# A change to a kernel

A Trainium2 kernel in raw Bass. Each change is traced through the code before it is run; then its result is given, and at the end why.

## The inputs

From the reference program:

~~~python
D_MODEL = 1024
BATCH = 1
SEQ = 1024
DEPTH = 1
DEC_BATCH = 1
DEC_SEQ = 32
PAST_LEN = 512
CHUNK = 64
N_META = 16
D_RG = 1024
N_RG_HEADS = 16
RG_HEAD_DIM = D_RG // N_RG_HEADS
RG_CONV = 4
RG_C = 8.0
D_CV = 1024
CV_CONV = 31
D_MIX = D_RG + D_CV
D_IN = 2 * D_RG + 3 * D_CV
EPS = 1e-6
kernel_name = 'hymba_rglru_conformer_stream_step'
_drawn_inputs = setup_inputs
def setup_inputs(seed: int = 0) -> dict:
    key = jax.random.key(seed)
    ks = jax.random.split(key, 24)
    f32 = jnp.float32
    nrm = lambda k, s, sc: jax.random.normal(k, s, f32) * sc
    u = jax.random.uniform(ks[12], (DEPTH, D_RG), f32, 0.9, 0.999)
    a0 = u ** (1.0 / RG_C)
    lam = jnp.log(a0) - jnp.log1p(-a0)
    return {
        'x_prompt': nrm(ks[0], (BATCH, SEQ, D_MODEL), 1.0),
        'x_sample': nrm(ks[1], (DEC_BATCH, DEC_SEQ, D_MODEL), 1.0),
        'state_rg_h': nrm(ks[2], (DEPTH, DEC_BATCH, D_RG), 0.5),
        'state_rg_conv': nrm(ks[3], (DEPTH, DEC_BATCH, RG_CONV - 1, D_RG), 1.0),
        'state_cv_conv': nrm(ks[4], (DEPTH, DEC_BATCH, CV_CONV - 1, D_CV), 0.5),
        'meta_tokens': nrm(ks[5], (N_META, D_MODEL), 1.0),
        'pre_norm_g': 1.0 + nrm(ks[6], (DEPTH, D_MODEL), 0.02),
        'w_in': nrm(ks[7], (DEPTH, D_MODEL, D_IN), D_MODEL ** -0.5),
        'rg_conv_w': nrm(ks[8], (DEPTH, RG_CONV, D_RG), RG_CONV ** -0.5),
        'rg_conv_b': nrm(ks[9], (DEPTH, D_RG), 0.02),
        'rg_wa': nrm(ks[10], (DEPTH, N_RG_HEADS, RG_HEAD_DIM, RG_HEAD_DIM), RG_HEAD_DIM ** -0.5),
        'rg_ba': nrm(ks[11], (DEPTH, D_RG), 0.02),
        'rg_wx': nrm(ks[13], (DEPTH, N_RG_HEADS, RG_HEAD_DIM, RG_HEAD_DIM), RG_HEAD_DIM ** -0.5),
        'rg_bx': nrm(ks[14], (DEPTH, D_RG), 0.02),
        'rg_lambda': lam,
        'cv_conv_w': nrm(ks[15], (DEPTH, CV_CONV, D_CV), CV_CONV ** -0.5),
        'cv_conv_b': nrm(ks[16], (DEPTH, D_CV), 0.02),
        'cv_ln_g': 1.0 + nrm(ks[17], (DEPTH, D_CV), 0.02),
        'cv_ln_b': nrm(ks[18], (DEPTH, D_CV), 0.02),
        'cv_w_pw2': nrm(ks[19], (DEPTH, D_CV, D_CV), D_CV ** -0.5),
        'cv_b_pw2': nrm(ks[20], (DEPTH, D_CV), 0.02),
        'w_out': nrm(ks[21], (DEPTH, D_MIX, D_MODEL), D_MIX ** -0.5),
        'post_norm_g': 1.0 + nrm(ks[22], (DEPTH, D_MODEL), 0.02),
    }
def setup_inputs(seed=0):
    import zlib
    import numpy as np
    out = dict(_drawn_inputs(seed))
    spreads = {}
    factors = {'rg_ba': 8.0,
     'rg_bx': 8.0,
     'cv_conv_b': 2.737,
     'cv_ln_g': 4.788,
     'cv_ln_b': 5.623,
     'cv_b_pw2': 3.459,
     'post_norm_g': 3.99}
    for name, (base, spread) in spreads.items():
        noise = np.random.default_rng([zlib.crc32(name.encode()), seed]).standard_normal(out[name].shape)
        drawn = base * np.exp(spread * noise) if base else spread * noise
        out[name] = __import__('jax').numpy.asarray(drawn.astype(out[name].dtype))
    for name, factor in factors.items():
        out[name] = (out[name] * factor).astype(out[name].dtype)
    return out
~~~

## The kernel

This version passes the check below. Parts that the changes do not touch are left out, as marked.

~~~python
from contextlib import ExitStack
import numpy as np
import concourse.bass as bass
from concourse import mybir
from concourse.alu_op_type import AluOpType as ALU
F32 = mybir.dt.float32
F32R = mybir.dt.float32r
ACT = mybir.ActivationFunctionType
P = 128
D = 1024
KT = D // P
META, SEQ, DEC = 16, 1024, 32
T = META + SEQ + DEC
TO = SEQ + DEC
EPS = 1e-6
XCH = [(0, 358), (358, 358), (716, 356)]
OCH = 352
assert sum(n for _, n in XCH) == T and 3 * OCH == TO
# ... lines 19 to 22 left out
R_CH = R_LEN // 3
# ... lines 24 to 64 left out
    return i * 30 + (15 * c0 + 3)
N_IN = NS * KT
N_PW = N_IN
N_OUT = N_IN + KT
LATE_PW, LATE_OUT = 0, KT
SQ_SLOT = [0, 1, 2, 3, 1, 4, 3, 2]
SQ_POOL = [(0, 1, 2), (2, 3, 4), (0, 2, 4)]
SQ_DVE = [(1, 4, 6), (3, 2, 8), (1, 3, 8), (0, 1, 8)]
DER_STEPS = 22
RTAPS_AT = [(0, 26), (2, 4), (3, 11), (4, 15), (5, 15), (6, 15), None]
SCAN_AT = [(1, 26), (3, 4), (4, 7), (5, 7), (6, 7), (7, 7), None]
PRODUCTS = [((0, 0), ALU.add, (0, 1)), ((0, 1), ALU.subtract, (1, 1)), ((1, 1), None, None),
            ((0, 0), ALU.add, (1, 1)), ((1, 0), ALU.add, (1, 1)), ((0, 0), None, None),
            ((1, 0), ALU.subtract, (0, 0))]
HT = KT // 2
STEPS = len(PRODUCTS) * HT
TH = TO // 2
TC = TH // 2
N_STAGE = 5
BLOCKS, FIRST_BLOCK = [], []
for _s in range(STEPS):
    FIRST_BLOCK.append(len(BLOCKS))
    _a, _op, _b = PRODUCTS[_s // HT]
    BLOCKS.append((_s, 0, _a))
    if _op is not None:
        BLOCKS.append((_s, 1, _b))
FINAL = 3 * HT
PAIRED = STEPS - 2
CHUNK_A, CHUNK_B = (2 * P, TH - 2 * P), (0, 2 * P)
def weight_sums(s):
    return sum(PRODUCTS[u // HT][1] is not None for u in range(s + 1))
def copies(s):
    return sum(u // HT in (0, 2, 3) for u in range(s + 1))
# ... lines 98 to 104 stand in the diff
def build(nc, x_prompt, x_sample, state_rg_h, state_rg_conv, state_cv_conv, meta_tokens, pre_norm_g,
          w_in, rg_conv_w, rg_conv_b, rg_wa, rg_ba, rg_wx, rg_bx, rg_lambda, cv_conv_w, cv_conv_b,
          cv_ln_g, cv_ln_b, cv_w_pw2, cv_b_pw2, w_out, post_norm_g,
          y_prompt, y_sample, rg_h_p, rg_c_p, cv_c_p, rg_h_s, rg_c_s, cv_c_s):
    top = [(nc.sbuf_base + 31) // 32 * 32]
    def take(nbytes):
        at = top[0]
        top[0] = at + (nbytes + 31) // 32 * 32
        assert top[0] <= nc.sbuf_usable_end, (top[0], nc.sbuf_usable_end)
        return at
    def at(name, shape, dt, offset):
        return nc.alloc_sbuf_tensor_at(name, [P] + shape, dt, offset=offset)
    def new(name, shape, dt=F32):
        return at(name, shape, dt, take(4 * int(np.prod(shape))))
    act_hi_at = top[0]
    act_hi = new("act_hi", [KT, T], F32R)
    act_lo = new("act_lo", [KT, T], F32R)
    conv_at = take(4 * KT * C_LEN)
    conv_out = at("conv_out", [KT, C_LEN], F32, conv_at)
    wstage_at = take(2 * 4 * D)
    wstage = at("wstage", [2, KT, P], F32, wstage_at)
    w_hi = new("w_hi", [2, KT, P], F32R)
    w_lo = new("w_lo", [2, KT, P], F32R)
    w2_at = take(2 * 4 * D)
    w2_hi = at("w2_hi", [KT, P], F32R, w2_at)
    w2_lo = at("w2_lo", [KT, P], F32R, w2_at + 4 * D)
    par = new("par", [KT, PARQ])
    ident = new("ident", [P])
    mean_w = new("mean_w", [P])
    eps_col = new("eps_col", [1])
    one_col = new("one_col", [1])
    WHI = [w_hi[:, 0], w_hi[:, 1], w2_hi[:, :, :]]
    WLO = [w_lo[:, 0], w_lo[:, 1], w2_lo[:, :, :]]
# ... lines 138 to 184 left out
    silu_l = at("silu_l", [2, TO], F32, cv_bufs)
    state_rows = at("state_rows", [D], F32, rstd_at)
    assert arena + 4 * KT * TO <= cv_bufs
    yr = at("yr", [KT, TO], F32, arena)
# ... lines 189 to 199 left out
    def y_cv(k, h):
        return conv_out[:, k, h * TH:(h + 1) * TH]
    def y_r(k, h):
        return yr[:, k, h * TH:(h + 1) * TH]
    def c_half(e, h):
        return c_out[:, e, h * TH:(h + 1) * TH]
    def b_of(p, k):
        if p == 1:
            return c_half(HT + k // 2, k % 2)
        return [y_r(k, 1), None, y_r(k, 0), y_r(k, 0), y_cv(k, 0), y_r(k, 1), y_cv(k, 1)][p]
    def b_hi(p, k):
        return (act_hi, act_lo)[p % 2][:, k, 0:TH]
    def b_lo(p, k):
        return (act_hi, act_lo)[p % 2][:, k, TH:2 * TH]
    ssq = [y_r(0, 0), y_r(1, 0)]
    o_small = [yr[0:16, 2:4, 0:512], yr[0:16, 4:6, 0:512]]
    X_HOME = [yr[:, 2 * i:2 * i + 2, TH:TH + 512] for i in range(4)] + [yr[0:16, 6:8, 0:512]]
# ... lines 217 to 224 left out
    silu_spill = nc.dram_tensor("silu_spill", [KT, P, TO], F32, kind="Internal").ap()
    yr_spill = nc.dram_tensor("yr_spill", [KT, P, TO], F32, kind="Internal").ap()
    ctx = ExitStack()
    with ctx:
        def sem(name):
            return ctx.enter_context(nc.semaphore(name))
# ... lines 231 to 279 left out
        a_done = sem("a_done")
        a2_done = sem("a2_done")
        ix_done = sem("ix_done")
        q_done = sem("q_done")
        i_raised = sem("i_raised")
        a2_raised = sem("a2_raised")
        root_done = sem("root_done")
        b_done = sem("b_done")
        h_done = sem("h_done")
        y_done = sem("y_done")
        cv_saved = sem("cv_saved")
        rg_saved = sem("rg_saved")
        h_saved = sem("h_saved")
        csummed = sem("csummed")
        st_read = sem("st_read")
        sgc_out = sem("sgc_out")
        yr_out = sem("yr_out")
        mean_done = sem("mean_done")
        centred = sem("centred")
        squared = sem("squared")
        sq_used = sem("sq_used")
        sq_paired = sem("sq_paired")
        sq_added = sem("sq_added")
        csum_ahead = sem("csum_ahead")
        ln_rstd = sem("ln_rstd")
        z_done = sem("z_done")
        ln_silu = sem("ln_silu")
        v_hi = sem("v_hi")
        v_lo = sem("v_lo")
        v_used = sem("v_used")
        st_turned = sem("st_turned")
        st_rows = sem("st_rows")
        st_out = sem("st_out")
# ... lines 313 to 322 stand in the diff
        oproj = sem("oproj")
        c_copied = sem("c_copied")
        c_added = sem("c_added")
        o_scaled = sem("o_scaled")
        c_set = sem("c_set")
        last_set = sem("last_set")
        o_sq = sem("o_sq")
        o_ssq = sem("o_ssq")
        ss_done = sem("ss_done")
        o_turned = sem("o_turned")
        o_placed = sem("o_placed")
        ss_root = sem("ss_root")
        ss_rs = sem("ss_rs")
        last_sqd = sem("last_sqd")
        y_ready = sem("y_ready")
        xr_loaded = [sem(f"xr_loaded{j}") for j in range(3)]
        y_stored = sem("y_stored")
        w_in_v = w_in.rearrange("d (k p) e -> p (d k) e", p=P)
        w_pw_v = cv_w_pw2.rearrange("d (k p) e -> p (d k) e", p=P)
        w_out_v = w_out.rearrange("d (h k p) e -> p (d h k) e", h=2, p=P)
        xp_v = x_prompt.rearrange("b t d -> (b t) d")
        xs_v = x_sample.rearrange("b t d -> (b t) d")
        first = P - META
        x_tiles = [[(0, meta_tokens, 0, META), (META, xp_v, 0, first)]]
        for t in range(1, 8):
            x_tiles.append([(0, xp_v, first + (t - 1) * P, P)])
        x_tiles.append([(0, xp_v, SEQ - META, META), (META, xs_v, 0, DEC)])
        x_rows = [P] * 8 + [META + DEC]
        NX = len(x_tiles)
        x_dmas = [len(t) for t in x_tiles]
        assert first + 7 * P == SEQ - META
        def x_landed(t):
            return 16 * sum(x_dmas[u] for u in range(t % 4, t + 1, 4))
# ... lines 356 to 361 left out
        def _(sp):
# ... lines 363 to 389 left out
            def load_next(i, c0, k, cols):
                sp.wait_ge(w_los, w_number(i, c0, k) - 2)
                after_reg_wait()
                load_w(w_stage(c0, k), cols)
            def spill_silu(c):
                sp.wait_ge(gc_read, 2 * c + 2)
                after_reg_wait()
                sp.dma_start(silu_spill[bass.ds(c, 1)], silu_gc[:, :]).then_inc(sgc_out, 16)
            def spill_y(c):
                sp.wait_ge(y_done, 2 * c + 2)
                after_reg_wait()
                sp.dma_start(yr_spill[bass.ds(c, 1)], y_rg[:, :]).then_inc(yr_out, 16)
            def loop_loads(i, c0, fst=False, last=False):
# ... lines 403 to 407 left out
                if last:
                    load_next(i, c0, W_GC + 1, w_in_cols("gr", c))
                    load_next(i, c0, W_GC + 2, w_in_cols("x", c + 1))
                    spill_y(c - 1)
                    load_next(i, c0, W_GC + 3, w_in_cols("gc", c + 1))
                else:
                    load_next(i, c0, W_GC + 1, w_in_cols("g", c + 2))
                    load_next(i, c0, W_GC + 2, w_in_cols("v", c + 2))
                    if not fst:
                        spill_y(c - 1)
                    load_next(i, c0, W_GC + 3, w_in_cols("gr", c))
            loop_loads(0, 0, fst=True)
            with sp.Fori(0, 2) as i:
                loop_loads(i, 1)
                loop_loads(i, 2)
            loop_loads(0, 5)
            loop_loads(0, 6, last=True)
            spill_silu(KT - 2)
            sp.wait_ge(w_los, N_IN - 2)
            load_w(1, w_in_cols("gr", KT - 1))
            sp.wait_ge(w_los, N_IN - 1)
            load_w(0, w_pw_v[:, :, 0:P])
            sp.wait_ge(w_los, N_IN)
            load_w(1, w_pw_v[:, :, P:2 * P])
            spill_y(KT - 2)
            spill_silu(KT - 1)
            sp.wait_ge(sgc_out, 16 * KT)
            sp.wait_ge(ln_rstd, 3)
            for h in range(2):
                sp.dma_start(silu_l[:, h], silu_spill[h]).then_inc(silu_loaded[h], 16)
            sp.wait_ge(late_los, LATE_PW + 1)
            load_w(0, w_pw_v[:, :, 2 * P:3 * P])
            sp.wait_ge(late_los, LATE_PW + 2)
            load_w(1, w_pw_v[:, :, 3 * P:4 * P])
            with sp.Fori(0, 2) as p:
                for h in range(2):
                    sp.wait_ge(yc, p * 2 + h + 1)
                    after_reg_wait()
                    sp.dma_start(silu_l[:, h], silu_spill[bass.ds(p * 2 + h + 2, 1)])\
                        .then_inc(silu_loaded[h], 16)
# ... lines 448 to 460 stand in the diff
                    if i < 2:
                        sp.wait_ge(late_los, LATE_PW + 7 + i)
                    elif i < 4:
                        sp.wait_ge(pw, 6)
                    else:
                        sp.wait_ge(st_out, 16 * 6)
                else:
                    u, was_second, _ = BLOCKS[i - N_STAGE]
                    if was_second:
                        sp.wait_ge(wo_added, weight_sums(u))
                    else:
                        sp.wait_ge(late_los, LATE_OUT + u + 1)
# ... lines 473 to 478 stand in the diff
                        ((0, prompt, c0, n), (n, sample, c0 + n - SEQ, rows - n)) if m > 0]
            def load_residual(j):
                for i, (c0, rows) in enumerate(OUT_TILES[j]):
# ... lines 482 to 489 stand in the diff
            sp.wait_ge(oproj, 6 * HT)
            load_residual(1)
            load_residual(2)
            stores = 0
            for j, tiles in enumerate(OUT_TILES):
                for i, (c0, rows) in enumerate(tiles):
                    n = TILE_BASE[j] + i
                    if j < 2:
                        sp.wait_ge(y_ready, n + 1)
                        for r, dst, r0, m in token_rows(y_prompt[0], y_sample[0], c0, rows):
                            sp.dma_start(dst[r0:r0 + m, :].rearrange("t (a n) -> t a n", a=2),
                                         X_HOME[n][r:r + m]).then_inc(y_stored, 16)
                            stores += 1
                    else:
                        for a in range(2):
                            sp.wait_ge(y_ready, TILE_BASE[2] + 2 * i + a + 1)
                            sp.dma_start(y_prompt[0][c0:c0 + rows, a * 512:(a + 1) * 512],
                                         X_HOME[n][0:rows, a]).then_inc(y_stored, 16)
                            stores += 1
            sp.wait_ge(y_stored, 16 * stores)
        @block.gpsimd
        def _(pool):
            pool.memset(ones[0:1, :], 1.0).then_inc(ones_set, 1)
            pool.memset(ident[:, :], 0.0).then_inc(consts, 1)
            pool.memset(mean_w[:, :], 1.0 / D).then_inc(consts, 1)
            pool.memset(eps_col[:, :], EPS).then_inc(consts, 1)
            pool.memset(one_col[:, :], 1.0).then_inc(consts, 1)
            pool.wait_ge(consts, 4)
            pool.affine_select(out=ident[:, :], in_=ident[:, :], compare_op=ALU.not_equal, fill=1.0,
                               base=0, pattern=[[-1, P]], channel_multiplier=1).then_inc(consts, 1)
            TT = pool.tensor_tensor
            def take_wait():
                pool.sem_inc(pool_steps, 1)
# ... lines 523 to 525 left out
            def add_one(d):
                pool.wait_ge(g_read, 2 * d + 2)
                take_wait()
                pool.tensor_scalar(tanh_g[:, :], tanh_g[:, :], 1.0, None, ALU.add).then_inc(one_added, 1)
# ... lines 530 to 559 left out
            def sum_channels(k):
# ... lines 561 to 564 left out
                TT(total, total, conv_out[:, bass.ds(k, 1), :], ALU.add).then_inc(csummed, 1)
            def lo_of(i, c0, k, slot):
                w_lo_part(slot, w_stage(c0, k), w_number(i, c0, k))
            def tile(c, fst=False, last=False):
# ... lines 569 to 576 left out
                else:
# ... lines 578 to 588 left out
                    if c == 2:
                        pool.wait_ge(conv_done, 2)
                        TT(csum[:, :], conv_out[:, 0, :], conv_out[:, 1, :], ALU.add).then_inc(csummed, 1)
                    elif c > 2:
                        sum_channels(c - 1)
                lo_of(0, c, W_NEXT_G, WSLOT["gr" if last else "g"])
                if last:
                    for k in range(1, RW):
# ... lines 597 to 599 left out
                        TT(rg_x[:, :], rg_x[:, :], r_product(k), ALU.add).then_inc(rtaps, 1)
# ... lines 601 to 610 left out
            for b in range(2):
                pool.dma_start(bx_row[:, :, b], bx_src[:, :, 1 - b]).then_inc(par_loaded, 16)
            for m, w in enumerate((rg_wa, rg_wx)):
                for b in range(2):
                    pool.dma_start(gate_w[64 * b:64 * b + 64, (m + b) % 2],
                                   w[0].rearrange("(c b) i j -> b i c j", b=2)[b]).then_inc(gatew_loaded, 16)
            w_lo_part(1, 1, 2)
            pool.wait_ge(par_turned, 1)
            pool.memset(rg_in[:, 0:RPAD], 0.0).then_inc(pads, 1)
            pool.memset(rg_in[:, R_SAMPLE_IN + DEC:R_IN + 1], 0.0).then_inc(pads, 1)
            pool.memset(cv_in[:, :, 0:CPAD], 0.0).then_inc(pads, 1)
            pool.wait_ge(pads, 3)
            w_lo_part(0, 0, 3)
            tile(0, fst=True)
            for c in range(1, 6):
                tile(c)
            tile(6, last=True)
            w_lo_part(WSLOT["x"], 1, N_IN - 2)
            w_lo_part(WSLOT["gc"], 0, N_IN - 1)
            sum_channels(KT - 2)
            w_lo_part(WSLOT["gr"], 1, N_IN)
            for n, (a, b, squares) in enumerate(SQ_POOL):
                pool.wait_ge(squared, squares)
                pool.wait_ge(sq_paired, n)
                TT(sqs[:, a, :], sqs[:, a, :], sqs[:, b, :], ALU.add).then_inc(sq_paired, 1)
            rg_low(KT - 1)
            y_part(KT - 1, 2 * KT + 1)
            def weight_sum(s):
                i, op = FIRST_BLOCK[s], PRODUCTS[s // HT][1]
                if op is not None:
                    for b in (i, i + 1):
                        pool.wait_ge(wo_loaded[b % N_STAGE], 16 * (b // N_STAGE + 1))
                    TT(OUT_STAGE[i % N_STAGE], OUT_STAGE[i % N_STAGE], OUT_STAGE[(i + 1) % N_STAGE], op)\
# ... lines 644 to 656 stand in the diff
                    TT(b_of(3, k), y_cv(k, 0), y_r(k, 1), ALU.add).then_inc(b_sum, 1)
                elif p == 5:
                    pool.wait_ge(b_sum, b_sums(3) + k + 1)
                    TT(b_of(5, k), y_cv(k, 1), y_r(k, 1), ALU.subtract).then_inc(b_sum, 1)
                elif p == 6:
# ... lines 662 to 676 stand in the diff
        @block.tensor
        def _(pe):
            def product(out, wh, wl, xh, xl, start, stop):
                pe.matmul(out, wh, xh, start=start, stop=False)
                pe.matmul(out, wh, xl, start=False, stop=False)
                return pe.matmul(out, wl, xh, start=False, stop=stop)
            def chunk(s, j, bank=None, between={}):
                bank = BANK[s][j] if bank is None else bank
                c0, n = (META + j * OCH, OCH) if s in ("gr", "gc") else XCH[j]
                w = WSLOT[s]
                for k in range(KT):
                    mm = product(ps[:, bank, 0:n], WHI[w][:, k], WLO[w][:, k],
                                 act_hi[:, k, c0:c0 + n], act_lo[:, k, c0:c0 + n], k == 0, k == KT - 1)
                    if k in between:
                        turn_x(between[k])
                mm.then_inc(proj, 1)
            def turn_x(t):
                rows = x_rows[t]
                pe.wait_ge(x_normed, t + 1)
                if t >= 5:
                    pe.wait_ge(x_lo, t - 1)
                elif t >= 3:
                    pe.wait_ge(x_lo, t - 2)
                for k in range(KT):
                    mm = pe.transpose(ps[:, X_BANK[t] + k // 4, k % 4 * P:k % 4 * P + rows],
                                      x_norm[0:rows, t % 3, k * P:(k + 1) * P], ident[0:rows, 0:rows])
                mm.then_inc(x_turned, 1)
            def gate_chunk(j, banks):
                cols = slice(j * R_CH, (j + 1) * R_CH)
                for n, (w, x) in enumerate(((gate_h, rg_xh), (gate_h, rg_xl), (gate_l, rg_xh))):
                    for head, bank in enumerate(banks):
                        r = slice(64 * head, 64 * head + 64)
                        mm = pe.matmul(ps[:, bank, 0:R_CH], w[r, :, :].rearrange("p m a -> p (m a)"), x[r, cols],
# ... lines 710 to 842 left out
            def pw_product(e, k, j):
                cols = slice(j * OCH, (j + 1) * OCH)
                hi, lo = (v0_hi[:, cols], v0_lo[:, cols]) if k == 0 else (act_hi[:, k, cols], act_lo[:, k, cols])
# ... lines 846 to 865 left out
            for e in range(2, KT):
                if e == KT - 1:
# ... lines 868 to 870 left out
                    pe.wait_ge(h_saved, 2 * KT)
# ... lines 872 to 876 left out
                pe.wait_ge(yc, e - 1)
# ... lines 878 to 885 left out
            def step_product(s, k, c0, n, bank):
                buf = (act_hi, act_lo)[s // HT % 2]
                return product(ps[:, bank, 0:n], WHI[s % 2][:, k], WLO[s % 2][:, k], buf[:, k, c0:c0 + n],
                               buf[:, k, TH + c0:TH + c0 + n], k == 0, k == KT - 1)
            def bank_free(s):
# ... lines 891 to 893 left out
                elif s == 1:
                    pe.wait_ge(yc, KT - 1)
                elif u // HT in (0, 2):
                    pe.wait_ge(c_copied, copies(u))
                elif u // HT == 1:
# ... lines 899 to 901 left out
            def turn_half(s):
# ... lines 903 to 905 left out
                if f == 0:
                    pe.wait_ge(yc, KT)
# ... lines 908 to 912 left out
                pe.transpose(ps[0:16, 5, 0:P], row[:, 4 * P:TH], ident[:, :]).then_inc(o_turned, 1)
# ... lines 914 to 946 left out
            half = STEPS - FINAL - 2
            c_a = [c_half(e, 1)[:, CHUNK_A[0]:TH] for e in (KT - 2, KT - 1)]
# ... lines 949 to 953 left out
            def sums_6a():
                pe.wait_ge(o_ssq, half + 1)
                pe.wait_ge(ss_root, 5)
                sums(1, ssq[1][:, CHUNK_A[0]:TH], True, False)
# ... lines 958 to 983 left out
        def _(act):
# ... lines 985 to 1097 left out
            def gates_chunk(c, b, j, banks):
                cols = slice(j * R_CH, (j + 1) * R_CH)
                for head, bank in enumerate(banks):
                    own, other = slice(64 * head, 64 * head + 64), slice(64 - 64 * head, 128 - 64 * head)
                    act.wait_ge(gates, 6 * c + 2 * j + head + 1)
                    A(ra[own, cols], ps[own, bank, 0:R_CH], ACT.Tanh, scale=0.5,
                      bias=par_rg[own, b, Q_BA:Q_BA + 1])
                    A(rd[own, cols], ps[other, bank, 0:R_CH], ACT.Tanh, scale=0.5,
                      bias=par_rg[other, b, Q_BX:Q_BX + 1]).then_inc(gates_read, 1)
            def decay(c, b, fst):
                act.wait_ge(gates_read, 6 * c + 6)
                if not fst:
                    act.wait_ge(h_saved, 2 * c)
# ... lines 1111 to 1128 left out
            def save_h(c):
                act.wait_ge(h_done, 2 * c + 2)
                for o, i in ((O_HP, META + SEQ - 1), (O_HS, R_SAMPLE + DEC - 1)):
                    A(states[:, c, o:o + 1], rb[:, i:i + 1], ACT.Copy).then_inc(h_saved, 1)
# ... lines 1133 to 1137 left out
            def silu_gr(n, banks, c):
                act.wait_ge(proj, n + 2)
                if not (isinstance(c, int) and c == 0):
                    act.wait_ge(yr_out, c * 16)
# ... lines 1142 to 1145 left out
            def tile(i, c0, fst=False, last=False):
# ... lines 1147 to 1189 left out
                if last:
                    for k in range(1, RW):
                        if k == 1:
                            act.wait_ge(conv_done, c + 1)
                        elif k == 3:
# ... lines 1195 to 1272 left out
            def last_silu(j):
                act.wait_ge(proj, n + 10 + j)
                act.wait_ge(yr_out, 16 * c)
# ... lines 1276 to 1303 left out
            act.wait_ge(h_done, 2 * c)
            act.wait_ge(b_done, c)
            gates_chunk(c, 1, 0, TAIL_GATE_BANK)
            for j in (1, 2):
                act.wait_ge(pw, j + 2)
                pw_weight(j + 4)
                gates_chunk(c, 1, j, TAIL_GATE_BANK)
            decay(c, 1, False)
            root(c)
            act.wait_ge(pw, KT - 3)
            pw_weight(KT - 1)
            act.wait_ge(st_turned, 1)
            for i in range(2):
                A(state_rows[0:NOUT, i * 512:(i + 1) * 512], ps[0:NOUT, i, :], ACT.Copy)\
                    .then_inc(st_rows, 1)
            def out_high(s):
                i = FIRST_BLOCK[s]
                if PRODUCTS[s // HT][1] is None:
                    act.wait_ge(wo_loaded[i % N_STAGE], 16 * (i // N_STAGE + 1))
                else:
                    act.wait_ge(wo_added, weight_sums(s))
                if s < 2:
                    act.wait_ge(pw, KT - 1 + s)
                else:
                    act.wait_ge(oproj, s - 1)
                A(WHI[s % 2], OUT_STAGE[i % N_STAGE], ACT.Copy).then_inc(w_his, 1)
            def operand_high(p, k):
                if p < 2:
                    if k < KT - 1:
                        act.wait_ge(v_used, k + 1)
                    else:
                        act.wait_ge(pw, KT)
                elif k < KT - 1:
# ... lines 1337 to 1343 stand in the diff
                p, i = divmod(s + 1, HT)
                if p + 1 < len(PRODUCTS):
                    for k in (2 * i, 2 * i + 1):
                        operand_high(p + 1, k)
            def two(row):
                return row.rearrange("p (j n) -> p j n", j=2)
            def place_half(f, e, h):
                act.wait_ge(o_turned, f + 1)
                if f == 0:
                    act.wait_ge(b_low, 4 * KT)
                A(c_half(e, h)[:, 0:4 * P], ps[:, 4, 0:4 * P], ACT.Copy)
                A(o_small[h][:, e // 4, e % 4 * P:(e % 4 + 1) * P], ps[0:16, 5, 0:P], ACT.Copy).then_inc(o_placed, 1)
            def place_a(e, bank):
                A(c_half(e, 1)[:, 2 * P:4 * P], ps[:, bank, 0:2 * P], ACT.Copy)
                A(o_small[1][:, e // 4, e % 4 * P:(e % 4 + 1) * P], ps[0:16, bank, 2 * P:3 * P], ACT.Copy)\
                    .then_inc(o_placed, 1)
            def roots(j):
                act.wait_ge(ss_done, j + 1)
                n, whole = TILE_BASE[j], sum(rows == P for c0, rows in OUT_TILES[j])
                A(rs_o[:, 0, n:n + whole], ps[:, 7, 0:whole], ACT.Sqrt, bias=eps_col[:, :]).then_inc(ss_root, whole)
# ... lines 1364 to 1370 stand in the diff
            out_high(1)
            act.preload_act_table(ACT.Sqrt)
            next_operand_high(-1)
            for s in range(PAIRED):
                p, ei = divmod(s, HT)
                out_high(s + 2)
                act.wait_ge(oproj, s + 1)
                got = ps[:, 2 * (s % 2):2 * (s % 2) + 2, 0:TC]
                if p > 0:
                    act.wait_ge(c_added, additions(s))
                if p == 0:
                    act.wait_ge(yc, KT)
                    A(two(c_half(ei, 1)), got, ACT.Copy).then_inc(c_copied, 1)
                elif p == 2:
                    act.wait_ge(b_low, 2 * KT)
                    A(two(c_half(HT + ei, 0)), got, ACT.Copy).then_inc(c_copied, 1)
                elif p == 3:
                    A(two(c_half(HT + ei, 1)), got, ACT.Copy).then_inc(c_copied, 1)
                if s >= FINAL:
                    f, e, h = s - FINAL, ei + (p in (4, 6)) * HT, p // 5
                    if p == 3:
                        act.wait_ge(c_copied, copies(s))
                    A(got, two(c_half(e, h)), ACT.Square).then_inc(o_sq, 1)
                    act.wait_ge(o_sq, f + 1)
                    A(c_half(e, h), c_half(e, h), ACT.Copy, scale=par[:, e, P_PG:P_PG + 1]).then_inc(o_scaled, 1)
                next_operand_high(s)
                if s == 5 * HT:
                    roots(0)
                if s == 6 * HT:
                    act.wait_ge(c_added, additions(6 * HT - 1))
                    A(c_scaled, c_half(KT - 1, 1)[:, 0:CHUNK_B[1]], ACT.Copy, scale=par[:, KT - 1, P_PG:P_PG + 1])\
                        .then_inc(c_set, 1)
                if s >= FINAL:
# ... lines 1404 to 1428 left out
        def _(dve):
# ... lines 1430 to 1475 left out
            chain(TS(s, z, 2.0, None, ALU.add))
# ... lines 1477 to 1480 left out
            for d in (15, 13, 11, 9, 7, 5, 3):
                chain(STT(out=poly, in0=poly, scalar=1.0 / d, in1=s2, op0=ALU.add, op1=ALU.mult))
            chain(STT(out=poly, in0=poly, scalar=1.0, in1=s, op0=ALU.add, op1=ALU.mult))
            chain(TS(neg, neg, 0.0, None, ALU.max))
            chain(TS(neg, neg, 0.5, None, ALU.mult))
            chain(TT(poly, poly, neg, ALU.add))
# ... lines 1487 to 1493 left out
            def tap(d, b, k):
# ... lines 1495 to 1497 left out
                if k == 0:
                    TS(acc, src, w, par_cv[:, b, P_CB:P_CB + 1], ALU.mult, ALU.add).then_inc(taps, 1)
                elif k < CPAD:
                    STT(out=acc, in0=src, scalar=w, in1=acc, op0=ALU.mult,
                        op1=ALU.add).then_inc(taps, 1)
                else:
                    STT(out=conv_out[:, bass.ds(d, 1), :].rearrange("p a n -> p (a n)"), in0=src, scalar=w,
                        in1=acc, op0=ALU.mult, op1=ALU.add).then_inc(conv_done, 1)
# ... lines 1506 to 1519 left out
            def rtap(c, b, k):
# ... lines 1521 to 1524 left out
                STT(out=rg_x[:, :], in0=rg_in[:, k:k + R_LEN], scalar=par_rg[:, b, P_RW + k:P_RW + k + 1],
                    in1=rg_x[:, :], op0=ALU.mult, op1=ALU.add).then_inc(rtaps, 1)
# ... lines 1527 to 1529 left out
            def scan(c, b):
                dve.wait_ge(b_done, c + 1)
                dve.tensor_tensor_scan(rb[:, 0:META + SEQ], ra[:, 0:META + SEQ], rc[:, 0:META + SEQ], 0.0,
                                       ALU.mult, ALU.add).then_inc(h_done, 1)
                dve.tensor_tensor_scan(rb[:, R_SAMPLE:R_SAMPLE + DEC], ra[:, R_SAMPLE:R_SAMPLE + DEC],
                                       rc[:, R_SAMPLE:R_SAMPLE + DEC], par_rg[:, b, P_H0:P_H0 + 1],
                                       ALU.mult, ALU.add).then_inc(h_done, 1)
            def save_h(c):
                dve.wait_ge(h_done, 2 * c + 2)
                for o, i in ((O_HP, META + SEQ - 1), (O_HS, R_SAMPLE + DEC - 1)):
                    dve.tensor_copy(states[:, bass.ds(c, 1), o:o + 1],
                                    rb[:, i:i + 1].rearrange("p (a n) -> p a n", a=1)).then_inc(h_saved, 1)
# ... lines 1542 to 1546 left out
            def ix_part(c):
                dve.wait_ge(gates_read, 6 * c + 6)
                STT(out=rd[:, :], in0=rd[:, :], scalar=1.0, in1=rg_x[:, :], op0=ALU.add,
                    op1=ALU.mult).then_inc(ix_done, 1)
            def q_part(c):
                dve.wait_ge(a2_done, c + 1)
                dve.wait_ge(ix_done, c + 1)
                STT(out=rc[:, :], in0=rc[:, :], scalar=1.0, in1=rb[:, :], op0=ALU.add,
# ... lines 1555 to 1562 left out
            def conv(d):
# ... lines 1564 to 1566 left out
                for k in range(3, CW):
                    rg_steps(d, k)
                    if d == KT - 1 and k == CPAD:
                        dve.wait_ge(csummed, KT - 2)
                        STT(out=csum[:, :], in0=cv_in[:, b, META + k:META + k + C_LEN],
                            scalar=par_cv[:, b, Q_CW + k:Q_CW + k + 1], in1=csum[:, :], op0=ALU.mult,
                            op1=ALU.add).then_inc(csum_ahead, 1)
                    tap(d, b, k)
            def first_input(o, n, t, bank):
                return STT(out=cv_in[:, 0, o:o + n], in0=tanh_g[:, t:t + n], scalar=1.0, in1=bank,
                           op0=ALU.add, op1=ALU.mult)
# ... lines 1578 to 1581 left out
            STT(out=cv_in[:, 0, CPAD:CPAD + 716].rearrange("p (j n) -> p j n", j=2),
                in0=tanh_g[:, 0:716].rearrange("p (j n) -> p j n", j=2), scalar=1.0, in1=ps[:, vb[0]:vb[0] + 2, 0:358],
                op0=ALU.add, op1=ALU.mult).then_inc(v_copied, 3)
# ... lines 1585 to 1594 left out
            TT(csum[:, :], csum[:, :], acc, ALU.add).then_inc(csummed, 1)
# ... lines 1596 to 1601 left out
            for n, (p, q, squares) in enumerate(SQ_DVE):
# ... lines 1603 to 1610 left out
                TT(sqs[:, p, :], sqs[:, p, :], sqs[:, q, :], ALU.add).then_inc(sq_added, 1)
# ... lines 1612 to 1636 left out
            def pw_out(k):
                h = k % 2
                dve.wait_ge(pw, k + 1)
                dve.wait_ge(silu_loaded[h], k // 2 * 16 + 16)
                STT(out=conv_out[:, k:k + 1, 0:TO].rearrange("p a (j n) -> p (a j) n", j=3),
                    in0=ps[:, PW_BANK[h]:PW_BANK[h] + 3, 0:OCH], scalar=par[:, k, P_B2:P_B2 + 1],
                    in1=silu_l[:, h].rearrange("p (j n) -> p j n", j=3), op0=ALU.add,
                    op1=ALU.mult).then_inc(yc, 1)
# ... lines 1645 to 1666 left out
            def operand_low(p, k):
                dve.wait_ge(b_high, p * KT + k + 1)
                TT(b_lo(p, k), b_of(p, k), b_hi(p, k), ALU.subtract).then_inc(b_low, 1)
            def next_operand_low(s):
                p, i = divmod(s + 1, HT)
                if p + 1 < len(PRODUCTS):
                    for k in (2 * i, 2 * i + 1):
                        operand_low(p + 1, k)
            def two(row):
                return row.rearrange("p (j n) -> p j n", j=2)
            def add_product(s, got):
# ... lines 1678 to 1682 left out
                elif p in (2, 3):
                    dve.wait_ge(c_added, additions(s - HT))
                    TT(two(c_half(ei, 0)), two(c_half(ei, 0)), got, ALU.add).then_inc(c_added, 1)
                elif p == 4:
                    dve.wait_ge(c_copied, copies(s))
                    TT(two(c_half(lower, 0)), two(c_half(lower, 0)), got, ALU.add).then_inc(c_added, 1)
                    TT(two(c_half(lower, 1)), two(c_half(lower, 1)), got, ALU.subtract).then_inc(c_added, 1)
                elif p == 5:
                    dve.wait_ge(c_added, additions(s - HT))
                    TT(two(c_half(ei, 1)), two(c_half(ei, 1)), got, ALU.add).then_inc(c_added, 1)
                    TT(two(c_half(lower, 1)), two(c_half(lower, 1)), got, ALU.add).then_inc(c_added, 1)
                elif p == 6:
                    dve.wait_ge(c_added, additions(s - HT))
                    TT(two(c_half(lower, 1)), two(c_half(lower, 1)), got, ALU.add).then_inc(c_added, 1)
            def add_squares(s, got):
                f, h = s - FINAL, s // HT // 5
                dve.wait_ge(o_sq, f + 1)
                if f % KT == 0:
                    dve.tensor_copy(two(ssq[h]), got).then_inc(o_ssq, 1)
                else:
                    dve.wait_ge(o_ssq, f)
                    TT(two(ssq[h]), two(ssq[h]), got, ALU.add).then_inc(o_ssq, 1)
            def rstd(j):
                n, whole = TILE_BASE[j], sum(rows == P for c0, rows in OUT_TILES[j])
                dve.wait_ge(ss_root, n + len(OUT_TILES[j]))
                dve.reciprocal(rs_o[:, 1, n:n + whole], rs_o[:, 0, n:n + whole]).then_inc(ss_rs, 1)
                if j < 2:
                    dve.reciprocal(rs_o[0:16, 1, n + whole:n + whole + 1],
                                   rs_o[0:16, 0, n + whole:n + whole + 1]).then_inc(ss_rs, 1)
            def y_out(j, i, a0=0, a1=2):
                n, (c0, rows) = TILE_BASE[j] + i, OUT_TILES[j][i]
                x = X_HOME[n][0:rows, a0:a1]
                if rows < P:
                    o = o_small[min(j, 1)]
                else:
                    x = x.rearrange("p a (b n) -> p a b n", b=4)
# ... lines 1719 to 1728 stand in the diff
                dve.wait_ge(oproj, s + 1)
                add_product(s, got)
                out_low(s + 2)
# ... lines 1732 to 1744 stand in the diff
                dve.wait_ge(oproj, PAIRED + i)
                dve.wait_ge(c_added, n0)
                row = c_half(e, 1)[:, c0:c0 + n]
                TT(row, row, ps[:, bank, 0:n], ALU.add).then_inc(c_added, 1)
            def add_chunk_squares(c0, n, bank, i):
                dve.wait_ge(o_sq, half + i)
                dve.wait_ge(o_ssq, half)
                part = ssq[1][:, c0:c0 + n]
                TT(part, part, ps[:, bank, 0:n], ALU.add).then_inc(o_ssq, 1)
            add_chunk(KT - 2, *CHUNK_A, 0, 1)
            add_chunk_squares(*CHUNK_A, 0, 1)
            add_chunk(KT - 1, *CHUNK_A, 2, 2)
            add_chunk(KT - 2, *CHUNK_B, 1, 3)
            add_chunk_squares(*CHUNK_B, 1, 2)
            rstd(1)
            dve.wait_ge(ss_rs, 4)
            dve.wait_ge(o_placed, half + 2)
            dve.wait_ge(xr_loaded[1], 16 * 4)
            y_out(1, 0)
            dve.wait_ge(oproj, PAIRED + 4)
            dve.wait_ge(c_set, 1)
            STT(out=o_last, in0=ps[:, 3, 0:CHUNK_B[1]], scalar=par[:, KT - 1, P_PG:P_PG + 1], in1=c_scaled,
                op0=ALU.mult, op1=ALU.add).then_inc(last_set, 1)
            add_chunk(KT - 1, *CHUNK_B, 3, 4)
            y_out(1, 1)
            y_out(1, 2)
            dve.wait_ge(o_turned, half + 4)
            dve.wait_ge(last_sqd, 2)
            dve.tensor_copy(c_half(KT - 1, 1)[:, 0:2 * P], ps[:, 5, 0:2 * P]).then_inc(o_placed, 1)
            rstd(2)
            dve.wait_ge(ss_rs, 5)
            dve.wait_ge(o_placed, half + 4)
            dve.wait_ge(xr_loaded[2], 16 * 2)
            for i in range(2):
                for a in range(2):
                    y_out(2, i, a, a + 1)
# ... lines 1781 to 1799 left out
~~~

## The check

Each version is built for the chip and then run in the instruction-level simulator with its race detector on. The run must end, and the outputs must be finite and agree with the reference within bounds. A version can fail by a data race, a semaphore race, a deadlock, NaN or inf, wrong values, a read of memory that it has not written, or a refusal by the build. The simulator fills memory that was never written with NaN and refuses most reads of bytes that still belong to an earlier tile.

## Change 1, to the kernel above

~~~diff
--- before.py
+++ after.py
@@ -98,7 +98,7 @@
 def additions(s):
     return sum((0, 1, 1, 1, 2, 2, 1)[u // HT] for u in range(s + 1))
 def b_sums(p):
-    return KT * sum(q in (1, 2, 3, 5, 6) for q in range(p))
+    return sum(KT // 2 if q == 1 else KT for q in range(p) if q in (1, 2, 3, 5, 6))
 OUT_TILES = [[(0, P), (P, P), (2 * P, P), (3 * P, P), (4 * P, 16)],
              [(TH + 2 * P, P), (TH + 3 * P, P), (TH + 4 * P, 16)], [(TH, P), (TH + P, P)]]
 TILE_BASE = [0, 5, 8]
@@ -313,10 +313,11 @@
         silu_loaded = [sem("silu_loaded0"), sem("silu_loaded1")]
         pw = sem("pw")
         yc = sem("yc")
-        yr_in = sem("yr_in")
+        yr_in = [sem("yr_in0"), sem("yr_in1")]
         wo_loaded = [sem(f"wo_loaded{i}") for i in range(N_STAGE)]
         wo_added = sem("wo_added")
         b_sum = sem("b_sum")
+        b_sum_v = sem("b_sum_v")
         b_high = sem("b_high")
         b_low = sem("b_low")
         b_used = sem("b_used")
@@ -448,13 +449,6 @@
                     sp.wait_ge(late_los, p * 2 + LATE_PW + 3 + h)
                     after_reg_wait()
                     load_w(h, w_pw_v[:, :, bass.ds(p * (2 * P) + (h + 4) * P, P)])
-            spill_y(KT - 1)
-            sp.wait_ge(yr_out, 16 * KT)
-            sp.wait_ge(h_saved, 2 * KT)
-            sp.dma_start(yr[:, :, :], yr_spill.rearrange("k p t -> p k t")).then_inc(yr_in, 16)
-            for h in range(2):
-                sp.wait_ge(yc, 4 + h + 1)
-                sp.dma_start(silu_l[:, h], silu_spill[6 + h]).then_inc(silu_loaded[h], 16)
             def load_out(i):
                 s, second, (m, h) = BLOCKS[i]
                 if i < N_STAGE:
@@ -473,6 +467,23 @@
                 e = m * HT + s % HT
                 sp.dma_start(OUT_STAGE[i % N_STAGE], w_out_v[:, (1 - h) * KT:(2 - h) * KT, e * P:(e + 1) * P])\
                     .then_inc(wo_loaded[i % N_STAGE], 16)
+            def load_silu(h):
+                sp.wait_ge(yc, 4 + h + 1)
+                sp.dma_start(silu_l[:, h], silu_spill[6 + h]).then_inc(silu_loaded[h], 16)
+            def load_yr(h):
+                cols = slice(h * TH, (h + 1) * TH)
+                sp.dma_start(yr[:, :, cols], yr_spill[:, :, cols].rearrange("k p t -> p k t")).then_inc(yr_in[h], 16)
+            load_out(0)
+            load_silu(0)
+            load_out(1)
+            spill_y(KT - 1)
+            sp.wait_ge(yr_out, 16 * KT)
+            sp.wait_ge(h_saved, 2 * KT)
+            load_yr(1)
+            load_silu(1)
+            load_out(2)
+            load_out(3)
+            load_yr(0)
             def token_rows(prompt, sample, c0, rows):
                 n = min(max(SEQ - c0, 0), rows)
                 return [(r, src, r0, m) for r, src, r0, m in
@@ -482,8 +493,8 @@
                     for r, src, r0, m in token_rows(xp_v, xs_v, c0, rows):
                         sp.dma_start(X_HOME[TILE_BASE[j] + i][r:r + m],
                                      src[r0:r0 + m, :].rearrange("t (a n) -> t a n", a=2)).then_inc(xr_loaded[j], 16)
-            for i in range(len(BLOCKS)):
-                if BLOCKS[i][0] == 5 * HT + 1 and BLOCKS[i][1] == 0:
+            for i in range(4, len(BLOCKS)):
+                if BLOCKS[i][:2] == (6 * HT + 2, 0):
                     sp.wait_ge(b_low, 6 * KT)
                     load_residual(0)
                 load_out(i)
@@ -644,13 +655,20 @@
                         .then_inc(wo_added, 1)
             def operand_sum(p, k):
                 if p == 1:
+                    if k % 2 == 1:
+                        return
                     if k == 0:
-                        pool.wait_ge(yr_in, 16)
+                        pool.wait_ge(yr_in[0], 16)
+                        pool.wait_ge(yr_in[1], 16)
                         pool.wait_ge(pw, KT)
                         pool.wait_ge(yc, KT)
+                        pool.wait_ge(st_out, 16 * 6)
                     TT(b_of(1, k), y_r(k, 0), y_r(k, 1), ALU.add).then_inc(b_sum, 1)
                 elif p == 2:
-                    pool.wait_ge(b_sum, b_sums(1) + k + 1)
+                    if k % 2 == 0:
+                        pool.wait_ge(b_sum, k // 2 + 1)
+                    else:
+                        pool.wait_ge(b_sum_v, k // 2 + 1)
                     TT(b_of(2, k), y_r(k, 0), y_cv(k, 0), ALU.subtract).then_inc(b_sum, 1)
                 elif p == 3:
                     pool.wait_ge(b_low, 2 * KT + k + 1)
@@ -662,15 +680,15 @@
                     pool.wait_ge(b_sum, b_sums(5) + k + 1)
                     TT(b_of(6, k), y_cv(k, 0), y_cv(k, 1), ALU.add).then_inc(b_sum, 1)
             weight_sum(0)
-            weight_sum(1)
             pool.wait_ge(st_rows, 2)
             for dst, row, n in ((rg_h_p[0], O_HP, 1), (rg_h_s[0], O_HS, 1), (rg_c_p[0, 0], O_RP, RPAD),
                                 (rg_c_s[0, 0], O_RS, RPAD), (cv_c_p[0, 0], O_CP, CPAD),
                                 (cv_c_s[0, 0], O_CS, CPAD)):
                 pool.dma_start(dst, state_rows[row:row + n, :]).then_inc(st_out, 16)
+            weight_sum(1)
             for s in range(STEPS):
-                if s >= 2:
-                    weight_sum(s)
+                if s + 2 < STEPS:
+                    weight_sum(s + 2)
                 for k in (2 * (s % HT), 2 * (s % HT) + 1):
                     operand_sum(s // HT + 1, k)
             pool.wait_ge(st_out, 16 * 6)
@@ -1337,7 +1355,9 @@
                     act.wait_ge(b_used, (p - 2) * (KT - 1) + k + 1)
                 else:
                     act.wait_ge(oproj, (p - 1) * HT)
-                if p in (1, 2, 3, 5, 6):
+                if p == 1:
+                    act.wait_ge((b_sum, b_sum_v)[k % 2], k // 2 + 1)
+                elif p in (2, 3, 5, 6):
                     act.wait_ge(b_sum, b_sums(p) + k + 1)
                 A(b_hi(p, k), b_of(p, k), ACT.Copy).then_inc(b_high, 1)
             def next_operand_high(s):
@@ -1364,7 +1384,7 @@
                 if j < 2:
                     A(rs_o[0:16, 0, n + whole:n + whole + 1], ps[0:16, 7, whole:whole + 1], ACT.Sqrt,
                       bias=eps_col[0:16, :]).then_inc(ss_root, 1)
-            act.wait_ge(yr_in, 16)
+            act.wait_ge(yr_in[1], 16)
             out_high(0)
             for k in range(KT):
                 operand_high(0, k)
@@ -1719,10 +1739,16 @@
                     o = c_out[:, 4 * a0:4 * a1, c0:c0 + P].rearrange("p (a b) n -> p a b n", b=4)
                 STT(out=x, in0=o, scalar=rs_o[0:rows, 1, n:n + 1], in1=x, op0=ALU.mult, op1=ALU.add).then_inc(y_ready, 1)
             out_low(0)
-            for k in range(KT):
+            for k in range(KT - 1):
                 operand_low(0, k)
             pw_out(KT - 1)
+            operand_low(0, KT - 1)
             out_low(1)
+            dve.wait_ge(yr_in[0], 16)
+            dve.wait_ge(yc, KT)
+            dve.wait_ge(st_out, 16 * 6)
+            for k in range(1, KT, 2):
+                TT(b_of(1, k), y_r(k, 0), y_r(k, 1), ALU.add).then_inc(b_sum_v, 1)
             next_operand_low(-1)
             for s in range(PAIRED):
                 got = ps[:, 2 * (s % 2):2 * (s % 2) + 2, 0:TC]
@@ -1732,13 +1758,13 @@
                 if s >= FINAL:
                     add_squares(s, got)
                 next_operand_low(s)
-                if s == 5 * HT + 1:
+                if s == 5 * HT + 2:
                     dve.wait_ge(o_placed, KT)
                     dve.wait_ge(xr_loaded[0], 16 * 5)
                     rstd(0)
                     dve.wait_ge(ss_rs, 2)
-                if s > 5 * HT:
-                    y_out(0, s - 5 * HT - 1)
+                for i in {5 * HT + 2: (0,), 5 * HT + 3: (1, 2), 6 * HT: (3,), 6 * HT + 1: (4,)}.get(s, ()):
+                    y_out(0, i)
             half = PAIRED - FINAL
             n0 = additions(PAIRED - 1)
             def add_chunk(e, c0, n, bank, i):
~~~

### Trace

1. Hunks in order.
 - `b_sums`: operand 1 now counts 4 instead of 8.
 - Semaphores: `yr_in` becomes a pair, `b_sum_v` is new.
 - SP: the block that spilled `y_rg`, loaded `yr` and loaded silu 6 and 7 goes. The new order is block 0, silu 6, block 1, spill, `yr` half 1, silu 7, blocks 2 and 3, `yr` half 0.
 - SP loop: starts at block 4; `load_residual(0)` moves from step 21 to step 26.
 - Pool: odd k of operand 1 dropped, `st_out` waits added, state DMAs put before `weight_sum(1)`, weight sums run two steps ahead.
 - ACT: waits on `b_sum`/`b_sum_v` by parity, and on `yr_in[1]` only.
 - DVE: `operand_low(0, 7)` after `pw_out(7)`, four odd sums into `c_out`, `y_out(0, …)` rescheduled to steps 22 to 25.

2. Removed waits on SP. The old block held `spill_y(KT - 1)`, `yr_out` 128, `h_saved` 16, and `yc` 5 and 6. All reappear. `load_yr(1)` stands after `yr_out` 128 and `h_saved` 16, and `load_yr(0)` is later still, so both overwrite the arena under the old guards. Each half increments its own semaphore once by 16, so a wait for 16 means the full half has landed.

3. Can SP now stall the pointwise stage? `load_out(0)` waits `late_los` 7, the low part of pointwise weight 6, before silu 6 is loaded. `pw_out(6)` needs silu 6, but it also needs `pw` 7, whose product needs weight 6's low part. That part therefore cannot depend on `pw_out(6)`. Weight 6 was loaded in the p = 1 trip of the `Fori`, and ACT converts it after `pw` 4. `load_silu(0)` then waits `yc` 5, fed by silu 4 from the same loop.

4. `load_out(1)` waits `late_los` 8, weight 7. I take it that ACT raises it after `act.wait_ge(pw, KT - 3)`, which is `pw` 5. `pw_out(7)` needs `pw` 8, hence this low part already, so silu 7 is not needed for it. `spill_y(7)` needs `y_done` 16 from `y_part(KT - 1, …)`, issued by the Pool before `weight_sum(0)`. No cycle is seen here.

5. Memory of blocks 0 and 1: the stage addresses are left out. Their guards, `late_los` 7 and 8, match weights 6 and 7 in `load_w` slots 0 and 1. The guards are unchanged, so only the implied later waits moved. Blocks 2 and 3 still follow `yr_out`, `h_saved` and `yc` 6 on SP.

6. DVE start. `operand_low(0, 0)` needs `b_high` 1, so ACT's `yr_in[1]` and `out_high(0)`, which needs `wo_added` 1 from blocks 0 and 1. All were issued on SP before `load_silu(1)`, or need nothing from `pw_out(7)`. `pw_out(7)` then needs silu 7, whose SP predecessors are closed in step 4. `operand_low(0, 7)` needs `b_high` 8; ACT waits only `pw` 8 for it. `out_low(1)` needs `wo_added` 2, from blocks 2 and 3. `b_low` still rises in k order.

7. Who writes the bytes of the odd sums? `b_of(1, k)` for k = 1, 3, 5, 7 is `c_half(4..7, 1)`. The reads are `y_r(k, 0)` after `yr_in[0]`, and `y_r(k, 1)` after `yr_in[1]` by way of ACT's `b_high`, which the DVE has waited for. So both halves are ordered, although the DVE names only one of them.

8. May `c_out` still hold something live? Its address is left out. Formerly the Pool wrote it after `pw` 8 and `yc` 8, and k ≥ 4 also after `weight_sum(2)`, whose block 4 waited `st_out` 96. The DVE writes k = 5 and 7 earlier than that, but with `dve.wait_ge(st_out, 16 * 6)`, `yc` 8, and `pw` 8 through `pw_out(7)`. `out_low(0)` and `out_low(1)` precede on that queue. The printed lines leave no lost guard. Those six DMAs wait `st_rows` 2, which ACT gives before `out_high(0)`; the DVE does not feed them at this point.

9. Operand 1 consumers. Odd k on ACT: `b_sum_v` ≥ k // 2 + 1, so k = 1 waits 1 and k = 7 waits 4. Even k = 6 waits `b_sum` 4. The Pool's operand 2 overwrites `y_r(k, 0)`; it waits `b_sum` k // 2 + 1 for even k and `b_sum_v` for odd, covering the sum that read it.

10. Counts: `b_sums(2)` = 4, `b_sums(3)` = 12, `b_sums(5)` = 20, `b_sums(6)` = 28. Operand 3 on ACT waits 13 to 20; operand 5 on the Pool also waits 13 to 20, after operand 3 read `y_r(k, 1)`; operand 6 on the Pool waits 21 to 28, after operand 5 read `y_cv(k, 1)`. The increments total 4, 12, 20, 28, 36. These agree.

11. Do weight sums two ahead deadlock? At trip 0, `weight_sum(2)` takes blocks 4 and 5: `st_out` 96, then `late_los` `LATE_OUT + 1`, which is `out_low(0)`. At trip 1, blocks 6 and 7 need `wo_added` 1 and `out_low(1)`. In the two-block products trip s needs `out_low(s)`, done in DVE trip s − 2. Before that the DVE needs `next_operand_low(s - 3)`, fed by Pool trip s − 2, already past.

12. Middle and end: `weight_sum(14)` at trip 12 takes blocks 24 and 25, reusing 19 and 20, so `out_low(12)`. `weight_sum(27)` at trip 25 takes 46 and 47, reusing 41 (a second, `wo_added`) and 42, so `out_low(25)`. `weight_sum(13)` and `weight_sum(25)` need only `out_low(10)` and `out_low(22)`. ACT's `out_high(s + 2)` finds its sum issued in Pool trip s. The chain moves forward.

13. `load_residual(0)` stands before block 44 (step 26). Block 43 reuses 38, so SP reaches it after `out_low(22)`, in DVE trip 20. `b_low` 48 comes in DVE trip 18. The DVE waits `xr_loaded[0]` 80 only in trip 22: five tiles, all prompt rows, five DMAs. No loop.

14. `y_out(0, …)`: trip 22 gives 0, trip 23 gives 1 and 2, trip 24 gives 3, trip 25 gives 4; `range(PAIRED)` ends at 25. All five run in order, so `y_ready` n + 1 still names tile n. The `o_placed` 8 wait is later than before. The columns below TH get no printed addition from product 5 on.

15. PSUM: `b_low` 8 now follows `pw_out(7)`, which only adds order before the output products. The odd sums use no PSUM, and their operands are full SBUF tiles starting at partition 0, legal for VectorE. Two added semaphores are small against the 256 on the core, of which some are reserved.

16. Weighing: the riskiest new access is the DVE's early write to `c_half(6, 1)` and `c_half(7, 1)`. It is closed by `dve.wait_ge(st_out, 16 * 6)` with `yc` and `pw` at 8. The other risk, SP reordering, closes by the `late_los` argument. No fault is found, so a pass is forecast, with some doubt from the hidden addresses.

Verdict before the run: it passes the check (chance of passing: 83 in 100).

### Result

The version passed the check. It also gave the right result on a Trainium2 chip.

## Why change 1 passed

A near version failed with a semaphore race:

~~~text
SemaphoreRace: Activation (I-5567) waits for semaphore $190 yr_in >= 16, which can be met by SP (I-405) (incremented it to 16) and also by SP (I-412) (incremented it to 32): on hardware the wait may pass after either.
~~~

From that version to this one:

~~~diff
--- before.py
+++ after.py
@@ -314,5 +314,5 @@
         pw = sem("pw")
         yc = sem("yc")
-        yr_in = sem("yr_in")
+        yr_in = [sem("yr_in0"), sem("yr_in1")]
         wo_loaded = [sem(f"wo_loaded{i}") for i in range(N_STAGE)]
         wo_added = sem("wo_added")
@@ -473,5 +473,5 @@
             def load_yr(h):
                 cols = slice(h * TH, (h + 1) * TH)
-                sp.dma_start(yr[:, :, cols], yr_spill[:, :, cols].rearrange("k p t -> p k t")).then_inc(yr_in, 16)
+                sp.dma_start(yr[:, :, cols], yr_spill[:, :, cols].rearrange("k p t -> p k t")).then_inc(yr_in[h], 16)
             load_out(0)
             load_silu(0)
@@ -659,7 +659,9 @@
                         return
                     if k == 0:
-                        pool.wait_ge(yr_in, 32)
+                        pool.wait_ge(yr_in[0], 16)
+                        pool.wait_ge(yr_in[1], 16)
                         pool.wait_ge(pw, KT)
                         pool.wait_ge(yc, KT)
+                        pool.wait_ge(st_out, 16 * 6)
                     TT(b_of(1, k), y_r(k, 0), y_r(k, 1), ALU.add).then_inc(b_sum, 1)
                 elif p == 2:
@@ -685,8 +687,7 @@
                 pool.dma_start(dst, state_rows[row:row + n, :]).then_inc(st_out, 16)
             weight_sum(1)
-            weight_sum(2)
             for s in range(STEPS):
-                if s + 3 < STEPS:
-                    weight_sum(s + 3)
+                if s + 2 < STEPS:
+                    weight_sum(s + 2)
                 for k in (2 * (s % HT), 2 * (s % HT) + 1):
                     operand_sum(s // HT + 1, k)
@@ -1384,5 +1385,5 @@
                     A(rs_o[0:16, 0, n + whole:n + whole + 1], ps[0:16, 7, whole:whole + 1], ACT.Sqrt,
                       bias=eps_col[0:16, :]).then_inc(ss_root, 1)
-            act.wait_ge(yr_in, 16)
+            act.wait_ge(yr_in[1], 16)
             out_high(0)
             for k in range(KT):
@@ -1744,6 +1745,7 @@
             operand_low(0, KT - 1)
             out_low(1)
-            dve.wait_ge(yr_in, 32)
+            dve.wait_ge(yr_in[0], 16)
             dve.wait_ge(yc, KT)
+            dve.wait_ge(st_out, 16 * 6)
             for k in range(1, KT, 2):
                 TT(b_of(1, k), y_r(k, 0), y_r(k, 1), ALU.add).then_inc(b_sum_v, 1)
~~~

The half-wise load of `yr` is the easiest place to break. `load_yr(1)` and `load_yr(0)` are two DMAs with no wait on the first's completion between them, and ACT wants only half 1 before `out_high(0)`.

In the near version both end in `.then_inc(yr_in, 16)`, and ACT has `act.wait_ge(yr_in, 16)`. The message says that I-405 takes `yr_in` to 16 and I-412 to 32, and that the wait may pass after either. Only `load_yr` increments `yr_in` in the printed lines, so these are `load_yr(1)` and then `load_yr(0)`.

The deciding rule is stated in the message and supported by the Trainium skill's DMA page: engines finish independently, and two DMAs in flight on one semaphore can fill a count before the first has landed. ACT could then copy `y_r(k, 1)` too early.

`.then_inc(yr_in[h], 16)` gives each half its own semaphore, incremented once, and `act.wait_ge(yr_in[1], 16)` can be met only by half 1. The Pool waits for both. The DVE names only `yr_in[0]` and gets half 1 through `b_high`, which ACT raises after its wait. In the first kernel one DMA loads all of `yr`, so its 16 had one source.

The `st_out` waits for the DVE's and Pool's sums were also added, and the Pool's weight sums went from three steps ahead to two; no run shows the effect of either alone.

The trace in hindsight. The forecast was right. Step 2 decided it: "Each half increments its own semaphore once by 16" is exactly what the near version lacked; step 7 completes it for the DVE. Step 16 ranks the write to `c_half(6, 1)` and `c_half(7, 1)` as riskiest, while the near run failed on `yr_in`.

Step 1 is false in "Pool: … `st_out` waits added": the Pool gets one, and the other is on the DVE. The operand counts 4, 12, 20, 28, 36 and the block reuses recount correctly.

Step 4's "ACT raises it" is wrong: `pw_weight`, whose body is not printed, makes only the high part on ACT, and `late_los` is raised by the low parts, which the DVE makes. Steps 5 and 8 rest on addresses left out. The pass settles those doubts for the checker; the separate chip run gave the right result.

To carry over. When one DMA load is split into parts and a reader wants only one part, check that its wait can be met only by that part's increments. One semaphore per part in flight does this; a shared count does so if the other part's increments are ordered after the wait or after the increments it counts.
